# A change to a kernel

A Trainium2 kernel in Tile. Each change is traced through the code before it is run; then its result is given, and at the end why.

## The inputs

From the reference program:

~~~python
D_MODEL = 1024
BATCH = 1
SEQ = 512
DEPTH = 1
DEC_BATCH = 8
DEC_SEQ = 1
PAST_LEN = 4096
PAGE_SIZE = 128
D_CONV_A = D_MODEL
K_A = 3
EXPAND = 2
D_INNER = EXPAND * D_MODEL
HEAD_DIM = 64
N_HEADS = D_INNER // HEAD_DIM
N_GROUPS = 4
HEADS_PER_GROUP = N_HEADS // N_GROUPS
D_STATE = 128
K_B = 4
CHUNK = 128
D_XBC = D_INNER + 2 * N_GROUPS * D_STATE
D_FF = 4 * D_MODEL
EPS = 1e-6
_SECTION_WIDTHS = [D_CONV_A, D_CONV_A, D_CONV_A, D_INNER, D_XBC, N_HEADS, D_MODEL, D_MODEL]
SPLIT_POINTS = [int(v) for v in np.cumsum(_SECTION_WIDTHS)[:-1]]
D_IN_PROJ = int(sum(_SECTION_WIDTHS))
kernel_name = 'hybrid_shortconv_ssd_decoder_step'
_drawn_inputs = setup_inputs
def setup_inputs(seed: int = 0) -> dict:
    key = jax.random.key(seed)
    ks = jax.random.split(key, 32)
    f32 = jnp.float32
    def nrm(k, shape, scale):
        return jax.random.normal(k, shape, f32) * scale
    Ld = DEPTH
    dt0 = jnp.exp(jax.random.uniform(ks[10], (Ld, N_HEADS), f32, math.log(1e-3), math.log(1e-1)))
    return {
        'x_prompt': nrm(ks[0], (BATCH, SEQ, D_MODEL), 1.0),
        'x_sample': nrm(ks[1], (DEC_BATCH, DEC_SEQ, D_MODEL), 1.0),
        'c_prompt': nrm(ks[2], (BATCH, D_MODEL), 1.0),
        'c_sample': nrm(ks[3], (DEC_BATCH, D_MODEL), 1.0),
        'state_shortconv': nrm(ks[4], (Ld, DEC_BATCH, K_A - 1, D_CONV_A), 1.0),
        'state_ssm_conv': nrm(ks[5], (Ld, DEC_BATCH, K_B - 1, D_XBC), 1.0),
        'state_ssm': nrm(ks[6], (Ld, DEC_BATCH, N_HEADS, HEAD_DIM, D_STATE), 0.5),
        'w_ada': nrm(ks[7], (Ld, D_MODEL, 6 * D_MODEL), 0.5 * D_MODEL ** -0.5),
        'b_ada': nrm(ks[8], (Ld, 6 * D_MODEL), 0.02),
        'norm1_g': 1.0 + nrm(ks[9], (Ld, D_MODEL), 0.05),
        'w_in': nrm(ks[11], (Ld, D_MODEL, D_IN_PROJ), D_MODEL ** -0.5),
        'conv_a_w': nrm(ks[12], (Ld, K_A, D_CONV_A), K_A ** -0.5),
        'w_a_out': nrm(ks[13], (Ld, D_CONV_A, D_MODEL), D_CONV_A ** -0.5),
        'conv_b_w': nrm(ks[14], (Ld, K_B, D_XBC), K_B ** -0.5),
        'conv_b_b': nrm(ks[15], (Ld, D_XBC), 0.02),
        'dt_bias': dt0 + jnp.log(-jnp.expm1(-dt0)),
        'a_log': jnp.log(jax.random.uniform(ks[16], (Ld, N_HEADS), f32, 1.0, 16.0)),
        'd_skip': 1.0 + nrm(ks[17], (Ld, N_HEADS), 0.1),
        'ssm_norm_g': 1.0 + nrm(ks[18], (Ld, D_INNER), 0.05),
        'w_b_out': nrm(ks[19], (Ld, D_INNER, D_MODEL), D_INNER ** -0.5),
        'w_o': nrm(ks[20], (Ld, D_MODEL, D_MODEL), D_MODEL ** -0.5),
        'norm2_g': 1.0 + nrm(ks[21], (Ld, D_MODEL), 0.05),
        'w_mlp1': nrm(ks[22], (Ld, D_MODEL, D_FF), D_MODEL ** -0.5),
        'w_mlp2': nrm(ks[23], (Ld, D_FF, D_MODEL), D_FF ** -0.5),
        'norm_f_g': 1.0 + nrm(ks[24], (D_MODEL,), 0.05),
    }
def setup_inputs(seed=0):
    import zlib
    import numpy as np
    out = dict(_drawn_inputs(seed))
    spreads = {}
    factors = {'d_skip': 7.04, 'ssm_norm_g': 6.596, 'norm2_g': 3.544}
    for name, (base, spread) in spreads.items():
        noise = np.random.default_rng([zlib.crc32(name.encode()), seed]).standard_normal(out[name].shape)
        drawn = base * np.exp(spread * noise) if base else spread * noise
        out[name] = __import__('jax').numpy.asarray(drawn.astype(out[name].dtype))
    for name, factor in factors.items():
        out[name] = (out[name] * factor).astype(out[name].dtype)
    return out
~~~

## The kernel

This version passes the check below. Parts that the changes do not touch are left out, as marked.

~~~python
from contextlib import ExitStack
import concourse.bass as bass
import concourse.tile as tile
from concourse import mybir
from concourse._compat import with_exitstack
from concourse.masks import make_identity, make_upper_triangular
F32 = mybir.dt.float32
F32R = mybir.dt.float32r
BF16 = mybir.dt.bfloat16
AF = mybir.ActivationFunctionType
ALU = mybir.AluOpType
AX = mybir.AxisListType
PSUM = bass.MemoryType.PSUM
DRAM = bass.MemoryType.DRAM
P = 128
D = 1024
KT = D // P
NP = 512
NS = 8
T = NP + NS
TH = T // 2
PART = ((256, 520), (0, 256))
PART_C = ((2, 3, 4), (0, 1))
NC = NP // P
NPAIR = 16
NXB = 24
NFF = 32
SLOT = 530
NSLOT = 63
EPS = 1e-6
PLAN = {'silu': [5, 10],
 'decay': [12, 15],
 'decay_from': 2,
 'decay_load': 7,
 'mask': [14, 15],
 'tok': [12, 15],
 'state': [15, 21],
 'out': [19, 25],
 'bc_silu': [7, 7],
 'bc': [12, 12],
 'split': [3, 3],
 'evac': 0,
 'order': {'scan3': 2, 'scan2': 5, 'scan1': 5, 'scan_w': -2, 'scan_m': 5},
 'split2': [0, 1],
 'evac2': 1,
 'ada': [14, 41],
 'ada_load': 10,
 'prep': 6,
 'slice': 12,
 'slice_load': 8,
 'rows': 5,
 'rows_a': 56,
 'ya': 6,
 'square': 6,
 'scale': [25, 38, 46, 55],
 'rstd': 11,
 'rstd_s': 17,
 'dt': [1, 10, 13],
 'u3': 9,
 'make_u2': 6,
 'lo_u2': 4,
 'hm': [1, 3],
 'last': [0, 2]}
C_B, C_C, C_H, C_Z, C_X = 0, 1024, 2048, 3072, 5120
C_DT, C_GA, C_GB = 8192, 8224, 9248
@with_exitstack
def tile_hybrid_step(
    ctx: ExitStack,
    tc: tile.TileContext,
    x_prompt, x_sample, c_prompt, c_sample, state_shortconv, state_ssm_conv, state_ssm,
    w_ada, b_ada, norm1_g, w_in, conv_a_w, w_a_out, conv_b_w, conv_b_b, dt_bias, a_log,
    d_skip, ssm_norm_g, w_b_out, w_o, norm2_g, w_mlp1, w_mlp2, norm_f_g,
    y_prompt, y_sample, nsc_prompt, nbc_prompt, nss_prompt, nsc_sample, nbc_sample, nss_sample,
):
# ... lines 75 to 78 left out
    V, S, G, PE, SY = nc.vector, nc.scalar, nc.gpsimd, nc.tensor, nc.sync
    cp = ctx.enter_context(tc.tile_pool(name="cp", bufs=1))
    wp = ctx.enter_context(tc.tile_pool(name="wp", bufs=3))
    ap = ctx.enter_context(tc.tile_pool(name="ap", bufs=NSLOT))
    sp = ctx.enter_context(tc.tile_pool(name="sp", bufs=4))
    pp = ctx.enter_context(tc.tile_pool(name="pp", bufs=2, space=PSUM))
    dp = ctx.enter_context(tc.tile_pool(name="dp", bufs=1, space=DRAM))
# ... lines 86 to 88 left out
    uid = [0]
    def nm(s):
        uid[0] += 1
        return f"{s}_{uid[0]}"
    def const(shape, name, dtype=F32):
        return cp.tile(shape, dtype, name=name, tag=name)
    def act(name, dtype=F32):
        return ap.tile([P, SLOT], dtype, name=nm(name), tag="act", bufs=NSLOT)
    def pre(name):
        return ap.tile([P, SLOT], F32, name=nm(name), tag="pre", bufs=3)
    def small(shape, name):
        return sp.tile(shape, F32, name=nm(name), tag="small", bufs=4)
    def aux(name):
        return pp.tile([P, 512], F32, name=nm(name), tag="aux", bufs=4)
    def mmtile(name):
        return pp.tile([P, 2, 512], F32, name=nm(name), tag="mm", bufs=2)
    def halves(ap_):
        return ap_.rearrange("p (h c) -> p h c", h=2)
    def chunks(ap_):
        return ap_.rearrange("p (c q) -> p c q", c=NC)
    def tt(out, in0, in1, op):
        V.tensor_tensor(out=out, in0=in0, in1=in1, op=op)
    def stt(out, in0, scalar, in1, op0=ALU.mult, op1=ALU.add):
        V.scalar_tensor_tensor(out=out, in0=in0, scalar=scalar, in1=in1, op0=op0, op1=op1)
    def ts_(out, in0, s1, s2=None, op0=ALU.mult, op1=ALU.add):
        if s2 is None:
            V.tensor_scalar(out=out, in0=in0, scalar1=s1, scalar2=None, op0=op0)
        else:
            V.tensor_scalar(out=out, in0=in0, scalar1=s1, scalar2=s2, op0=op0, op1=op1)
    def a_copy(out, in_, func=AF.Copy, **kw):
        S.activation(out=out, in_=in_, func=func, **kw)
    def mm(out, lhsT, rhs, start=True, stop=True):
        PE.matmul(out, lhsT=lhsT, rhs=rhs, start=start, stop=stop)
    xa = {}
    def load_xa(c, h):
        xa[c, h] = t = act("xa")
        src = x_prompt[c * P:(c + 1) * P] if c < NC else x_sample
        SY.dma_start(out=t[0:P if c < NC else NS, 0:512], in_=src[:, h * 512:(h + 1) * 512])
# ... lines 127 to 129 left out
    SY.dma_start(out=cl[0:2, :], in_=c_prompt.rearrange("r (h n) -> (r h) n", h=2))
    SY.dma_start(out=cl[2:18, :], in_=c_sample.rearrange("r (h n) -> (r h) n", h=2))
# ... lines 132 to 149 left out
        G.dma_start(out=p1[r0:r0 + n * len(keys), :], in_=src)
# ... lines 151 to 153 left out
    G.dma_start(out=p2[0:96, :], in_=conv_b_w[0].rearrange("k (n p) -> (k n) p", p=P))
    ones = const([P, P], "ones")
    G.memset(ones, 1.0)
    tri = const([P, P], "tri")
    make_upper_triangular(nc, tri, val=1.0, diag=True)
    wdt = act("wdt")[:, 0:256].rearrange("p (k n) -> p k n", n=32)
    G.dma_start(out=wdt, in_=w_in[:, C_DT:C_DT + 32].rearrange("(k p) n -> p k n", p=P))
    bc_rows = state_ssm_conv[0].rearrange("b k (t p) -> (b k t) p", p=P)
    G.dma_start(out=pw1[:, 0:384].rearrange("r (g p) -> r g p", p=P),
                in_=bc_rows[0:384].rearrange("(g r) p -> r g p", r=P))
    G.dma_start(out=pw1[0:120, 384:512], in_=bc_rows[384:504])
    G.dma_start(out=stb[0:72, :], in_=bc_rows[504:576])
    G.dma_start(out=sta, in_=state_shortconv[0].rearrange("b k (t p) -> (b k t) p", p=P))
    bias_h = const([P, 32], "bias_h")
    G.dma_start(out=bias_h, in_=dt_bias.partition_broadcast(P).rearrange("q o h -> q (o h)"))
    alog_h = const([P, 32], "alog_h")
    G.dma_start(out=alog_h, in_=a_log.partition_broadcast(P).rearrange("q o h -> q (o h)"))
    dsk_h = const([P, 32], "dsk_h")
    G.dma_start(out=dsk_h, in_=d_skip.partition_broadcast(P).rearrange("q o h -> q (o h)"))
# ... lines 173 to 178 left out
    def load_ada(prms, blk):
        out = {}
        for kq in range(4):
            for prm in prms:
                c0 = D * prm + 256 * blk
                v = out[prm, kq] = act("wa")[:, 0:512].rearrange("p (k n) -> p k n", n=256)
                SY.dma_start(out=v, in_=w_ada[256 * kq:256 * kq + 256, c0:c0 + 256]
                             .rearrange("(k p) n -> p k n", p=P))
        return out
    def ada_block(wt, prms, blk, gkey=None):
# ... lines 189 to 193 left out
        ms = sp.tile([P, P], F32, name=nm("ms"), tag="ms", bufs=2)
        a_copy(ms, ps[:, 0:P])
        def rest():
            ps2 = aux("padt")
            PE.transpose(ps2[:, 0:P], ms, ident)
            view = ps2[:, 0:P].rearrange("p (j r) -> p j r", j=4)
            for i, prm in enumerate(prms):
                m = const([P, 2, 9], f"mod_{prm}_{blk}")
                tt(m, view[:, 2 * i:2 * i + 2, 0:9],
                   par("b_ada", 8 * prm + 2 * blk, 2).unsqueeze(2).to_broadcast([P, 2, 9]), ALU.add)
                if gkey and prm in (1, 4):
                    stt(m, m, 1.0, par(gkey, 2 * blk, 2).unsqueeze(2).to_broadcast([P, 2, 9]), ALU.add, ALU.mult)
                mod[prm, blk] = m
        return rest
    def mp(prm, k):
        return mod[prm, k // 2][:, k % 2, 0:1]
    def msm(prm, k):
        return mod[prm, k // 2][:, k % 2, 1:9]
    wins, tiles, splits, rests = [], {}, {}, []
    hooks, mid, end = {}, 1, 3
    mats = {"in": w_in, "a": w_a_out, "b": w_b_out, "o": w_o, "m1": w_mlp1, "m2": w_mlp2}
    def win(mat, r0, c0, i, xs, evac=None, first=True, last=True, n1=TH):
        wins.append(((mat, r0, c0), i, xs, evac, first, last, n1))
    def load_w(key):
        if key not in tiles:
            mat, r0, c0 = key
            t = wp.tile([P, KT, 256], F32, name=nm("wt"), tag="w", bufs=3)
            SY.dma_start(out=t, in_=mats[mat][r0:r0 + D, c0:c0 + 256].rearrange("(k p) n -> p k n", p=P))
            tiles[key] = t
    def load_half(key, kh):
        mat, r0, c0 = key
        if key not in tiles:
            tiles[key] = wp.tile([P, KT, 256], F32, name=nm("wt"), tag="w", bufs=3)
        SY.dma_start(out=tiles[key][:, 4 * kh:4 * kh + 4, :],
                     in_=mats[mat][r0 + 512 * kh:r0 + 512 * kh + 512, c0:c0 + 256].rearrange("(k p) n -> p k n", p=P))
    def split_half(n, kh):
        key, i = wins[n][0:2]
        if n not in splits:
            splits[n] = [wp.tile([P, KT, P], F32R, name=nm(x), tag=x, bufs=3) for x in ("wh", "wl")]
        (hi, lo), ks = splits[n], slice(4 * kh, 4 * kh + 4)
        src = tiles[key][:, ks, i * P:(i + 1) * P]
        a_copy(hi[:, ks], src)
        tt(lo[:, ks], src, hi.bitcast(F32)[:, ks], ALU.subtract)
    def split_w(n):
        key, i = wins[n][0:2]
        src = tiles[key][:, :, i * P:(i + 1) * P]
        hi = wp.tile([P, KT, P], F32R, name=nm("wh"), tag="wh", bufs=3)
        lo = wp.tile([P, KT, P], F32R, name=nm("wl"), tag="wl", bufs=3)
        a_copy(hi, src)
        splits[n] = (hi, lo)
        def rest():
            tt(lo, src, hi.bitcast(F32), ALU.subtract)
        rests.append(rest)
    def half(ps, h):
        return ps[h] if isinstance(ps, list) else ps[:, h, :]
    def product_part(ps, n, ks, h):
        hi, lo = splits[n]
        xs, first, last = wins[n][2](), *wins[n][4:6]
        c0, c1 = PART[h]
        for k in ks:
            xh, xl = xs[k]
            for i, (w_, x_) in enumerate(((hi, xh), (hi, xl), (lo, xh))):
                mm(ps[:, 0, 0:c1 - c0], w_[:, k, :], x_[:, c0:c1], first and k == 0 and i == 0,
                   last and k == KT - 1 and i == 2)
    def product(ps, n, ks):
        hi, lo = splits[n]
        xs, first, last, n1 = wins[n][2](), *wins[n][4:7]
        for k in ks:
            xh, xl = xs[k]
            for i, (w_, x_) in enumerate(((hi, xh), (hi, xl), (lo, xh))):
                for h in range(2):
                    nh = n1 if h else TH
                    mm(half(ps, h)[:, 0:nh], w_[:, k, :], x_[:, h * TH:h * TH + nh],
                       first and k == 0 and i == 0, last and k == KT - 1 and i == 2)
    def split(v, n=T):
        hi = act("hi", F32R)
        lo = act("lo", F32R)
        a_copy(hi[:, 0:n], v[:, 0:n])
        tt(lo[:, 0:n], v[:, 0:n], hi.bitcast(F32)[:, 0:n], ALU.subtract)
        return hi, lo
    def at(q, w, fn, *args):
        hooks.setdefault(4 * w + q, []).append((fn, args))
    def run(w, q):
        while 4 * w + q in hooks:
            for fn, args in sorted(hooks.pop(4 * w + q), key=lambda h: PLAN["order"].get(h[0].__name__, 0)):
                fn(*args)
    rst = const([P, 11, NXB], "rst")
# ... lines 281 to 286 left out
    ct, btok, cbm = {}, {}, {}
    ys = [None] * NPAIR
    def xbc_evac(ps, w, t):
        raw, cv = act("raw"), act("cv")
# ... lines 291 to 295 left out
        for k in (2, 1, 0):
            stt(cv[:, 3 - k:NP], raw[:, 0:NP - 3 + k], par2[:, 24 * k + t:24 * k + t + 1], cv[:, 3 - k:NP])
        V.tensor_copy(out=rst[:, :, t], in_=raw[:, NP - 3:T])
        xbc[t] = cv
        def finish():
            stt(cv[:, NP:T], raw[:, NP:T], par2[:, 72 + t:73 + t], pb[:, t, :])
            a_copy(cv[:, 0:T], cv[:, 0:T], AF.Silu)
            if t < 16:
                V.tensor_copy(out=xs_all[:, :, t], in_=cv[:, NP:T])
            else:
                g, dst = t % 4, bexp if t < 20 else cexp
                V.tensor_copy(out=dst[:, :, 4 * g:4 * g + 4], in_=cv[:, NP:T].unsqueeze(2).to_broadcast([P, NS, 4]))
        if t < 16:
            e = t % 2
# ... lines 310 to 315 left out
    def bc_group(g):
        bt, ct_ = xbc.pop(16 + g), xbc.pop(20 + g)
        pt, pcb = aux("pbt"), aux("pcb")
        for c in range(NC):
            cs = slice(c * P, (c + 1) * P)
            PE.transpose(pt[:, cs], bt[:, cs], ident)
            mm(pcb[:, cs], bt[:, cs], ct_[:, cs])
        btok[g], cbm[g], ct[g] = act("btok"), act("cbm"), ct_
        a_copy(btok[g][:, 0:NP], pt)
        a_copy(cbm[g][:, 0:NP], pcb)
    scan, acb = {}, {}
    ascr = dp.tile([32, NP], F32, name="ascr", tag="ascr")
    def load_decay(j):
        acb[j] = [act("acb")[:, 0:NP] for _ in range(2)]
        for h in range(2):
            SY.dma_start(out=acb[j][h], in_=ascr[2 * j + h].partition_broadcast(P))
    def scan_w(j):
        st = scan[j] = {}
        pab = acb.pop(j, None)
        if pab is None:
            pab = [aux("pab") for _ in range(2)]
            for h in range(2):
                mm(pab[h], selb[:, 2 * j + h:2 * j + h + 1].to_broadcast([96, P]), at3)
        e2 = st["e2"] = act("e2")
        segs = st["seg"] = [act("seg") for _ in range(2)]
        for h in range(2):
            hd, rows, sv = 2 * j + h, slice(64 * h, 64 * h + 64), chunks(segs[h][:, 0:NP])
            tt(sv, chunks(pab[h]), acs[:, :, hd:hd + 1].to_broadcast([P, NC, P]), ALU.subtract)
            G.affine_select(out=sv, in_=sv, pattern=[[0, NC], [1, P]], compare_op=ALU.is_ge, fill=-1e30,
                            base=0, channel_multiplier=-1)
            a_copy(e2[rows, 0:384], pab[h][rows, P:NP], AF.Exp)
        for h in range(2):
            a_copy(segs[h][:, 0:NP], segs[h][:, 0:NP], AF.Exp)
    def scan_m(j):
        for seg in scan[j]["seg"]:
            tt(seg[:, 0:NP], seg[:, 0:NP], cbm[j // 4][:, 0:NP], ALU.mult)
    def scan1(j):
        hv, xT_, st = slice(2 * j, 2 * j + 2), xbc[j], scan[j]
        ptx = aux("ptx")
        for c in range(NC):
            PE.transpose(ptx[:, c * P:(c + 1) * P], xT_[:, c * P:(c + 1) * P], ident)
        pv = ptx.rearrange("p (c h e) -> p c h e", c=NC, h=2)
        for key, f in (("xdec", dd), ("xdt", dtt)):
            st[key] = act(key)
            tt(st[key][:, 0:NP].rearrange("p (c h e) -> p c h e", c=NC, h=2), pv,
               f[:, 0:NC, hv].unsqueeze(3).to_broadcast([P, NC, 2, 64]), ALU.mult)
    def scan2(j):
        g, st = j // 4, scan[j]
        pst = aux("pst")
        for c in range(NC):
            cs = slice(c * P, (c + 1) * P)
            mm(pst[:, cs], btok[g][:, cs], st["xdec"][:, cs])
        hc = st["hc"] = act("hc")
        a_copy(hc[:, 0:P], pst[:, 0:P])
        for c in range(1, NC):
            for h in range(2):
                a = c * P + h * 64
                stt(hc[:, a:a + 64], hc[:, a - P:a - P + 64], cd[:, c, 2 * j + h:2 * j + h + 1], pst[:, a:a + 64])
    def scan3(j):
        g, st, xT_, sz = j // 4, scan.pop(j), xbc.pop(j), szt.pop(j)
        hc, e2 = st["hc"], st["e2"]
        pyd, pyo = aux("pyd"), aux("pyo")
        for c in range(NC):
            cs = slice(c * P, (c + 1) * P)
            for h in range(2):
                mm(pyd[64 * h:64 * h + 64, cs], st["xdt"][:, c * P + 64 * h:c * P + 64 * h + 64], st["seg"][h][:, cs])
        for c in range(1, NC):
            cs = slice(c * P, (c + 1) * P)
            mm(pyo[:, cs], hc[:, (c - 1) * P:c * P], ct[g][:, cs])
        PE.transpose(pyo[:, 0:P], hc[:, 3 * P:4 * P], ident)
        y = act("y")
        stt(y[:, 0:NP], xT_[:, 0:NP], dcol[:, j:j + 1], pyd)
        tt(e2[:, 0:384], pyo[:, P:NP], e2[:, 0:384], ALU.mult)
        hf = sp.tile([P, P], F32, name=nm("hf"), tag="hf", bufs=2)
        a_copy(hf, pyo[:, 0:P])
        tt(y[:, P:NP], y[:, P:NP], e2[:, 0:384], ALU.add)
        tt(y[:, 0:NP], y[:, 0:NP], sz[:, 0:NP], ALU.mult)
        ys[j] = y
        at(end, cur[0] + 1, lambda: SY.dma_start(
            out=nss_prompt[0, 0, 2 * j:2 * j + 2].rearrange("h p n -> (h p) n"), in_=hf))
    def z_evac(ps, w, j):
        t = act("sz")
        a_copy(halves(t[:, 0:T]), ps[:, :, 0:TH], AF.Silu)
        V.tensor_copy(out=szs[:, j, :], in_=t[:, NP:T])
        szt[j] = t
    cg, acv, ya, yah = {}, {}, {}, []
    def ac_evac(ps, w, k):
        cg[k] = act("cg")
        a_copy(halves(cg[k][:, 0:T]), ps[:, :, 0:TH])
    def ah_evac(ps, w, k):
        m, cv = act("m"), act("acv")
        tt(halves(m[:, 0:T]), ps[:, :, 0:TH], halves(cg.pop(k)[:, 0:T]), ALU.mult)
        acv[k] = cv
        def finish():
            a_copy(cv[:, 0:NP], m[:, 0:NP], AF.Copy, scale=par("ca2", k))
            for kk in (1, 0):
                stt(cv[:, 2 - kk:NP], m[:, 0:NP - 2 + kk], par(f"ca{kk}", k), cv[:, 2 - kk:NP])
            stt(cv[:, NP:T], m[:, NP:T], par("ca2", k), pa[:, k, :])
            V.tensor_copy(out=mst[:, :, k], in_=m[:, NP - 2:T])
        at(end, w + 1, finish)
    def ab_evac(ps, w, k):
        t = ya[k] = acv.pop(k)
        tt(halves(t[:, 0:T]), ps[:, :, 0:TH], halves(t[:, 0:T]), ALU.mult)
    smp = {}
    st_in = state_ssm[0].rearrange("b (j h) p n -> (b j) (h p n)", h=2)
    st_out = nss_sample[0].rearrange("b (j h) p n -> (b j) (h p n)", h=2)
    def sample_prep():
        swk = act("swk")
        smp["x"], smp["b"], smp["c"], smp["y"] = (swk[:, i * P:(i + 1) * P] for i in range(4))
        smp["dec"] = const([P, 2], "sdec")
        a_copy(smp["dec"], sdt[:, 1, :], AF.Exp)
        pq = aux("pq")
        for i, t in enumerate((xs_all, bexp, cexp)):
            PE.transpose(pq[:, i * P:(i + 1) * P], t.rearrange("p b j -> p (b j)"), ident)
        for h in range(2):
            ts_(smp["x"][:, h * 64:(h + 1) * 64], pq[:, h * 64:(h + 1) * 64], sdt[:, 0, h:h + 1])
        V.tensor_copy(out=smp["b"], in_=pq[:, P:2 * P])
        V.tensor_copy(out=smp["c"], in_=pq[:, 2 * P:3 * P])
    def sample_load(q):
        smp[q] = act("hn")
        SY.dma_start(out=smp[q][:, 0:512], in_=st_in[:, q * 512:(q + 1) * 512])
    def sample_slice(q):
        hn, t1 = smp.pop(q), act("t1")
        v3 = lambda t: t[:, 0:512].rearrange("p (e n) -> p e n", n=P)
        tt(v3(t1), smp["x"][:, 4 * q:4 * q + 4].unsqueeze(2).to_broadcast([P, 4, P]),
           smp["b"].unsqueeze(1).to_broadcast([P, 4, P]), ALU.mult)
        stt(hn[:, 0:512], hn[:, 0:512], smp["dec"][:, q // 16:q // 16 + 1], t1[:, 0:512])
        tt(v3(t1), v3(hn), smp["c"].unsqueeze(1).to_broadcast([P, 4, P]), ALU.mult)
        V.tensor_reduce(out=smp["y"][:, 4 * q:4 * q + 4], in_=v3(t1), op=ALU.add, axis=AX.X)
        at(end, cur[0] + 1, lambda: SY.dma_start(out=st_out[:, q * 512:(q + 1) * 512], in_=hn[:, 0:512]))
# ... lines 446 to 454 left out
        V.tensor_reduce(out=ysq, in_=yq.rearrange("p b (g j) -> p g b j", g=4), op=ALU.add, axis=AX.X)
# ... lines 456 to 459 left out
    def conv_states(t0):
        stg = act("stg")
        V.tensor_copy(out=stg[:, 0:88].rearrange("p (r t) -> p r t", t=8), in_=rst[:, :, t0:t0 + 8])
        at(end, cur[0], conv_rows, t0, stg)
    def conv_rows(t0, stg):
        pr = aux("pr")
        PE.transpose(pr[0:88, 0:P], stg[:, 0:88], ident)
        rt = act("rt")
        a_copy(rt[0:88, 0:P], pr[0:88, 0:P])
        def out():
            for r in range(11):
                dst = nbc_prompt[0, 0, r] if r < 3 else nbc_sample[0, r - 3, 2]
                SY.dma_start(out=dst[t0 * P:(t0 + 8) * P].rearrange("(t p) -> t p", p=P),
                             in_=rt[r * 8:r * 8 + 8, 0:P])
        at(end, cur[0] + 1, out)
    def conv_states_a():
        pr = aux("pr")
        PE.transpose(pr[0:80, 0:P], mst.rearrange("p r t -> p (r t)"), ident)
        rt = act("rt")
        a_copy(rt[0:80, 0:P], pr[0:80, 0:P])
        def out():
            for r in range(10):
                dst = nsc_prompt[0, 0, r] if r < 2 else nsc_sample[0, r - 2, 1]
                SY.dma_start(out=dst.rearrange("(t p) -> t p", p=P), in_=rt[r * 8:r * 8 + 8, 0:P])
            SY.dma_start(out=nbc_sample[0, :, 0:2, :], in_=state_ssm_conv[0, :, 1:3, :])
            SY.dma_start(out=nsc_sample[0, :, 0:1, :], in_=state_shortconv[0, :, 1:2, :])
        at(end, cur[0] + 1, out)
    def rstd_small(v, n, r, rows=P):
        q = small([P, n], "q")[0:rows]
        a_copy(r, v, AF.Sqrt)
        V.reciprocal(out=r, in_=r)
        stt(q, r, -0.5, r, ALU.mult, ALU.mult)
        tt(q, q, v, ALU.mult)
        stt(r, q, 1.5, r, ALU.add, ALU.mult)
    def row_means(sqs, inv, v, base=None, cs_=range(5)):
        n, pq = len(sqs), aux("pq")
        for i, sq in enumerate(sqs):
# ... lines 497 to 506 left out
    def rstd_rows(sqs, inv, r):
        v = small([P, 5 * len(sqs)], "v")
        V.memset(v, 1.0)
        row_means(sqs, inv, v)
        rstd_small(v, 5 * len(sqs), r)
    def spread(r, n, i, out):
        prb, prs = aux("prb"), aux("prs")
        for c in range(NC):
            mm(prb[:, c * P:(c + 1) * P], r[:, c * n + i:c * n + i + 1].to_broadcast([P, P]), ident)
        mm(prs[:, 0:NS], r[0:NS, NC * n + i:NC * n + i + 1].to_broadcast([NS, P]), ident[0:NS, 0:NS])
        a_copy(out[:, 0:NP], prb)
        V.tensor_copy(out=out[:, NP:T], in_=prs[:, 0:NS])
    def add_square(acc, t, first, n=T):
        d = acc if first else act("sqt")
        a_copy(d[:, 0:n], t[:, 0:n], AF.Square)
        if not first:
            tt(acc[:, 0:n], acc[:, 0:n], d[:, 0:n], ALU.add)
    grp = {}
    yn = [None] * NPAIR
    def norm_a(g, i):
        if i == 0:
            grp[g] = act("sq")
        for j in (4 * g + 2 * i, 4 * g + 2 * i + 1):
            add_square(grp[g], ys[j], j == 4 * g, NP)
    NR = 4 * T // 20
    rn, vn = const([NR, 20], "rn"), const([NR, 20], "vn")
    nscr = dp.tile([2, 4, T], F32, name="nscr", tag="nscr")
    def norm_r():
        ps, ps_s = aux("pn"), aux("pn")
        for cols, p in ((slice(0, NP), ps), (slice(NP, T), ps_s)):
            for g in range(4):
                mm(p[32 * g:32 * g + 32, 0:cols.stop - cols.start], ones[:, 0:32], grp[g][:, cols])
        vs = act("vs")
        ts_(vs[:, 0:NP], ps, 1.0 / 512, EPS)
        ts_(vs[:, NP:T], ps_s[:, 0:NS], 1.0 / 512, EPS)
        for g in range(4):
            SY.dma_start(out=nscr[0, g:g + 1], in_=vs[32 * g:32 * g + 1, 0:T])
        SY.dma_start(out=vn, in_=nscr[0].rearrange("g t -> (g t)").rearrange("(p n) -> p n", n=20))
    def norm_s():
        rstd_small(vn, 20, rn, NR)
        SY.dma_start(out=nscr[1].rearrange("g t -> (g t)").rearrange("(p n) -> p n", n=20), in_=rn)
        for g in range(4):
            grp[g] = act("rb")
            SY.dma_start(out=grp[g][:, 0:T], in_=nscr[1, g].partition_broadcast(P))
    def norm_c(g, i):
        for j in (4 * g + 2 * i, 4 * g + 2 * i + 1):
            y = ys[j]
            stt(y[:, 0:T], y[:, 0:T], par("ng", j), grp[g][:, 0:T], ALU.mult, ALU.mult)
            yn[j] = split(y)
    ma, gate, mg = {}, {}, []
    gscr = dp.tile([16, P, T], F32, name="gscr", tag="gscr")
    def g_evac(ps, w, k):
        sg = act("sg")
        a_copy(halves(sg[:, 0:T]), ps[:, :, 0:TH], AF.Sigmoid)
        at(end, w + 1, lambda: SY.dma_start(out=gscr[k], in_=sg[:, 0:T]))
    def load_gate(k):
        gate[k] = pre("sgr")
        SY.dma_start(out=gate[k][:, 0:T], in_=gscr[k])
    def ao_evac(ps, w, k):
        ma[k] = act("ma")
        tt(halves(ma[k][:, 0:T]), ps[:, :, 0:TH], halves(gate.pop(k)[:, 0:T]), ALU.mult)
    def bo_evac(ps, w, k):
        s = act("s")
        tt(halves(s[:, 0:T]), ps[:, :, 0:TH], halves(gate.pop(8 + k)[:, 0:T]), ALU.mult)
        tt(s[:, 0:T], s[:, 0:T], ma.pop(k)[:, 0:T], ALU.add)
        mg.append(split(s))
    x2, u2, u3 = [], [], []
    sq2 = {}
    def residual(x_, xo, ps, prm, o):
        t = small([P, NS], "rs")
        tt(t, ps[:, 1, NP - TH:TH], msm(prm, o), ALU.mult)
        tt(t, t, xo[:, NP:T], ALU.add)
        stt(halves(x_[:, 0:T]), ps[:, :, 0:TH], mp(prm, o), halves(xo[:, 0:T]))
        V.tensor_copy(out=x_[:, NP:T], in_=t)
    xrs = {}
    def load_x(k):
        xrs[k] = pre("xr")
        SY.dma_start(out=xrs[k][:, 0:T], in_=xscr[k])
# ... lines 585 to 591 left out
        V.tensor_copy(out=v[:, T:T + 9], in_=mod[3, k // 2][:, k % 2, :])
# ... lines 593 to 598 left out
    def norm2_r():
        rstd_rows([sq2[0]], 1.0 / D, rx)
    def norm2_b():
        sq2[1] = act("rb")
        spread(rx, 1, 0, sq2[1])
    hm = []
    def make_u2(k):
        us, v, hi = small([P, NS], "us"), act("v2"), act("hi", F32R)
        rb, x_ = sq2[1], x2[k]
        gt = G.tensor_tensor
        gt(out=us, in0=x_[:, NP:T], in1=rb[:, NP:T], op=ALU.mult)
        gt(out=us, in0=us, in1=msm(4, k), op=ALU.mult)
        gt(out=v[:, NP:T], in0=us, in1=msm(3, k), op=ALU.add)
        stt(v[:, 0:NP], x_[:, 0:NP], mp(4, k), rb[:, 0:NP], ALU.mult, ALU.mult)
        a_copy(hi[:, 0:NP], v[:, 0:NP], AF.Identity, bias=mp(3, k))
        a_copy(hi[:, NP:T], v[:, NP:T])
        u3.append((v, hi))
    def make_u2_lo(k):
        v, hi = u3[k]
        lo = act("lo", F32R)
        stt(lo[:, 0:NP], v[:, 0:NP], mp(3, k), hi.bitcast(F32)[:, 0:NP], ALU.add, ALU.subtract)
        G.tensor_tensor(out=lo[:, NP:T], in0=v[:, NP:T], in1=hi.bitcast(F32)[:, NP:T], op=ALU.subtract)
        u3[k] = hi, lo
# ... lines 622 to 629 left out
        V.tensor_copy(out=sh, in_=ps[:, 1, TH:TH + 9])
# ... lines 631 to 634 left out
    def m1_square(r):
        hi, lo = act("hi", F32R), act("lo", F32R)
        tt(r[:, 0:T], r[:, 0:T], r[:, 0:T], ALU.mult)
        a_copy(hi[:, 0:T], r[:, 0:T])
        at(PLAN["hm"][1], cur[0], m1_lo, r, hi, lo)
    def m1_lo(r, hi, lo):
        tt(lo[:, 0:T], r[:, 0:T], hi.bitcast(F32)[:, 0:T], ALU.subtract)
        hm.append((hi, lo))
    gbc = []
    def load_g():
        for h in range(2):
            gbc.append(pre("gbc"))
            SY.dma_start(out=gbc[h][:, 0:512], in_=norm_f_g[h * 512:(h + 1) * 512].partition_broadcast(P))
    yo = [[None, None] for _ in range(5)]
    def m2_evac(ps, w, o, half):
        residual(x2[o], x2[o], ps, 5, o)
        if half:
            if o == 0:
                sqf.insert(0, act("sqf"))
            add_square(sqf[0], x2[o], o == 0)
            if o == KT - 2:
                V.memset(vf, 1.0)
                at(end, w + 1, row_means, sqf, 1.0 / D, vf)
            at(mid, w + 1, finish_tile, o)
# ... lines 659 to 661 left out
    def last_evac(ps, h):
        o, (c0, c1) = KT - 1, PART[h]
        x_ = x2[o]
        stt(x_[:, c0:min(c1, NP)], ps[:, 0, 0:min(c1, NP) - c0], mp(5, o), x_[:, c0:min(c1, NP)])
        if not h:
            t = small([P, NS], "rs")
            tt(t, ps[:, 0, NP - c0:T - c0], msm(5, o), ALU.mult)
            tt(x_[:, NP:T], t, x_[:, NP:T], ALU.add)
            sqf.insert(0, act("sqf"))
        a_copy(sqf[0][:, c0:c1], x_[:, c0:c1], AF.Square)
    def last_rstd(h):
        cs = PART_C[h]
        row_means(sqf[0:1], 1.0 / D, vf, vf, cs)
        a, b = cs[0], cs[-1] + 1
        rstd_small(vf[:, a:b], b - a, rf[:, a:b])
    def last_out(h):
        for c in PART_C[h]:
            n = P if c < NC else NS
            for g in range(2):
                t = yo[c][g][0:n, 0:512]
                if g == 0:
                    ts_(t, t, rf[0:n, c:c + 1])
                else:
                    a_copy(t, t, AF.Copy, scale=rf[0:n, c:c + 1])
                dst = y_prompt[0, c * P:(c + 1) * P] if c < NC else y_sample.rearrange("b l d -> (b l) d")
                SY.dma_start(out=dst[:, g * 512:(g + 1) * 512], in_=t)
    def finish_tile(o, cs=range(5)):
        h, i = o // 4, o % 4
        if i == 0:
            for c in range(5):
                yo[c][h] = act("yo")
        pt, pts = aux("pt"), aux("pts")
        for c in cs:
            if c < NC:
# ... lines 696 to 700 left out
            src = pt[:, c * P:(c + 1) * P] if c < NC else pts[0:NS, 0:P]
            tt(yo[c][h][0:n, i * P:(i + 1) * P], src, gbc[h][0:n, i * P:(i + 1) * P], ALU.mult)
    u = []
    U = lambda: u
    def in_pair(c0, evac, *keys):
        for i in range(2):
            win("in", 0, c0, i, U, lambda ps, w, i=i: evac(ps, w, keys[i]))
    def bc_pairs(g):
        in_pair(C_X + 2048 + g * P, xbc_evac, 16 + g, 17 + g)
        in_pair(C_X + 2560 + g * P, xbc_evac, 20 + g, 21 + g)
    for i in range(8):
        if i % 4 == 0:
            bc_pairs(i // 2)
        for e in range(2):
            at(PLAN["decay"][e], len(wins), scan_w, 2 * i + e)
            if 2 * i + e >= PLAN["decay_from"]:
                at(PLAN["decay"][e] - PLAN["decay_load"], len(wins), load_decay, 2 * i + e)
            at(PLAN["mask"][e], len(wins), scan_m, 2 * i + e)
        in_pair(C_X + 256 * i, xbc_evac, 2 * i, 2 * i + 1)
        in_pair(C_Z + 256 * i, z_evac, 2 * i, 2 * i + 1)
    W_A = len(wins)
    for q in range(4):
        for c0, evac in ((C_C, ac_evac), (C_H, ah_evac), (C_B, ab_evac)):
            in_pair(c0 + 256 * q, evac, 2 * q, 2 * q + 1)
    W_GA = len(wins)
    for q in range(4):
        in_pair(C_GA + 256 * q, g_evac, 2 * q, 2 * q + 1)
    W_GB = len(wins)
    for q in range(4):
        in_pair(C_GB + 256 * q, g_evac, 8 + 2 * q, 9 + 2 * q)
    W_AO = len(wins)
    for k in range(KT):
        win("a", 0, 256 * (k // 2), k % 2, lambda: yah, lambda ps, w, k=k: ao_evac(ps, w, k))
    W_BO = len(wins)
    for k in range(KT):
        for a in range(2):
            win("b", D * a, 256 * (k // 2), k % 2, lambda a=a: yn[8 * a:8 * a + 8],
                (lambda ps, w, k=k: bo_evac(ps, w, k)) if a else None, a == 0, a == 1)
    W_WO = len(wins)
    for k in range(KT):
        win("o", 0, 256 * (k // 2), k % 2, lambda: mg, lambda ps, w, k=k: wo_evac(ps, w, k))
    W_M = len(wins)
    W_U3 = W_M + PLAN["u3"]
    for hf_ in range(2):
        for q in range(16):
            late = len(wins) >= W_U3
            win("m1", 0, 2048 * hf_ + 256 * (q // 2), q % 2, lambda v=u3 if late else u2: v, m1_evac,
                n1=TH if late else SLOT - TH)
        for k in range(KT):
            for a in range(2):
                win("m2", 2048 * hf_ + D * a, 256 * (k // 2), k % 2, lambda a=a, h=hf_: hm[16 * h + 8 * a:16 * h + 8 * a + 8],
                    (lambda ps, w, k=k, h=hf_: m2_evac(ps, w, k, h)) if a else None, a == 0, a == 1)
    NW = len(wins)
    def split_ya(k):
        yah.append(split(ya.pop(k)))
    ada_w = {}
    def ada_load(prms, k):
        ada_w[prms, k] = []
        for prm in prms:
            for i in range(2):
                t = act("wa")
                SY.dma_start(out=t[:, 0:512], in_=w_ada[k * P:(k + 1) * P, D * prm + 512 * i:D * prm + 512 * i + 512])
                ada_w[prms, k].append(t)
    def ada_step(prms, k):
        if k == 0:
            ada_w[prms] = aux("pada")
        ps = ada_w[prms]
        for j, t in enumerate(ada_w.pop((prms, k))):
            mm(ps[32 * j:32 * j + 32, :], cT[:, k, :], t[:, 0:512], k == 0, k == KT - 1)
        if k == KT - 1:
            ms = act("ms")
            a_copy(ms[:, 0:512], ps)
            at(mid, cur[0] + 1, ada_finish, prms, ms)
# ... lines 774 to 823 left out
    def loads_to(n):
        while state["load"] < len(load_order) and firsts[load_order[state["load"]]] <= n:
            load_w(load_order[state["load"]])
            state["load"] += 1
    def splits_to(n, whole=True):
        while state["split"] < NW and state["split"] <= n:
            split_w(state["split"])
            state["split"] += 1
        while whole and rests:
            rests.pop(0)()
# ... lines 834 to 845 left out
    def x_square(c, h):
        n = P if c < NC else NS
        a_copy(junk[0:n, 0:512], xa[c, h][0:n, 0:512], AF.Square, accum_out=ssq[0:n, c, h:h + 1])
# ... lines 849 to 856 left out
    def x_tile(k):
        px = aux("px")
        for c in range(NC):
            PE.transpose(px[:, c * P:(c + 1) * P], xa[c, k // 4][:, (k % 4) * P:(k % 4 + 1) * P], ident)
        xT.append(act("xT"))
        V.tensor_copy(out=xT[k][:, 0:NP], in_=px)
# ... lines 863 to 865 left out
    for k in range(4):
        x_tile(k)
    pc = aux("pc")
    for k in range(4):
        PE.transpose(pc[:, k * 32:k * 32 + 18], cl[:, k * P:(k + 1) * P], ident[0:18, 0:18])
    V.tensor_copy(out=cT[:, :, 0:9].rearrange("p (h k) r -> p k r h", h=2),
                  in_=pc[:, 0:P].rearrange("p (k x) -> p k x", x=32)[:, :, 0:18].rearrange("p k (r h) -> p k r h", h=2))
    pxs = aux("pxs")
    for k in range(KT):
        PE.transpose(pxs[:, k * NS:(k + 1) * NS], xa[4, k // 4][0:NS, (k % 4) * P:(k % 4 + 1) * P],
                     ident[0:NS, 0:NS])
    V.tensor_copy(out=xss, in_=pxs[:, 0:KT * NS].rearrange("p (k n) -> p k n", n=NS))
    for k in range(4, 6):
        x_tile(k)
    def par(key, i, n=1):
        return par1[:, P1[key] + i:P1[key] + i + n]
    ssum = const([P, 5], "ssum")
    tt(ssum, ssq[:, :, 0], ssq[:, :, 1], ALU.add)
    rst1 = const([P, 5], "rst1")
    ts_(ssum, ssum, 1.0 / D, EPS)
    rstd_small(ssum, 5, rst1)
    for k in range(6, KT):
        x_tile(k)
    prb, prs = aux("prb"), aux("prs")
    for c in range(NC):
        mm(prb[:, c * P:(c + 1) * P], rst1[:, c:c + 1].to_broadcast([P, P]), ident)
    mm(prs[:, 0:NS], rst1[0:NS, 4:5].to_broadcast([NS, P]), ident[0:NS, 0:NS])
    rb1 = act("rb1")
    xns = const([P, KT, NS], "xns")
    V.tensor_copy(out=rb1[:, 0:NP], in_=prb)
    tt(xns, xss, prs[:, 0:NS].unsqueeze(1).to_broadcast([P, KT, NS]), ALU.mult)
    for k in range(KT):
        V.tensor_copy(out=xT[k][:, NP:T], in_=xss[:, k, :])
    sel = const([96, 32], "sel")
    selb = const([96, 32], "selb", BF16)
    for q in range(3):
        V.tensor_copy(out=sel[32 * q:32 * q + 32, :], in_=ident[32 * q:32 * q + 32, 32 * q:32 * q + 32])
    V.tensor_copy(out=selb, in_=sel)
    ppar = aux("ppar")
    PE.transpose(ppar[:, 0:P], p1, ident)
    PE.transpose(ppar[:, P:P + 96], p2[0:96, :], ident[0:96, 0:96])
    V.tensor_copy(out=par1, in_=ppar[:, 0:P])
    V.tensor_copy(out=par2, in_=ppar[:, P:P + 96])
    xr = []
    def norm_x(b):
        for k in range(2 * b, 2 * b + 2):
            xr.append(act("xr"))
            tt(xr[k][:, 0:NP], xT[k][:, 0:NP], rb1[:, 0:NP], ALU.mult)
    def make_u(b):
        us = small([P, 2, NS], "us")
        vs = [act("v") for _ in range(2)]
        for i in range(2):
            k = 2 * b + i
            hi, lo = act("hi", F32R), act("lo", F32R)
            a_copy(hi[:, 0:NP], xr[k][:, 0:NP], AF.Identity, scale=mp(1, k), bias=mp(0, k))
            ts_(vs[i][:, 0:NP], xr[k][:, 0:NP], mp(1, k), mp(0, k))
            if i == 0:
                tt(us, xns[:, 2 * b:2 * b + 2, :], mod[1, b][:, :, 1:9], ALU.mult)
                tt(us, us, mod[0, b][:, :, 1:9], ALU.add)
            a_copy(hi[:, NP:T], us[:, i, :])
            tt(lo[:, 0:NP], vs[i][:, 0:NP], hi.bitcast(F32)[:, 0:NP], ALU.subtract)
            tt(lo[:, NP:T], us[:, i, :], hi.bitcast(F32)[:, NP:T], ALU.subtract)
            u.append((hi, lo))
    pb = const([P, NXB, NS], "pb")
    pa = const([P, KT, NS], "pa")
    def cached_rows():
        ps, ps1 = aux("pcs"), aux("pcs")
        for g in range(4):
            n = P if g < 3 else 120
# ... lines 935 to 942 left out
        for k in range(3):
            w_ = par2[:, 24 * k:24 * k + 24].unsqueeze(1)
            dst = tmp if k else pbv
            tt(dst[:, 0:7, :], v7[:, :, k, :], w_.to_broadcast([P, 7, NXB]), ALU.mult)
            tt(dst[:, 7:8, :], v1[:, :, k, :], w_, ALU.mult)
            if k:
                tt(pbv, pbv, tmp, ALU.add)
        tt(pbv, pbv, par("cbb", 0, 24).unsqueeze(1).to_broadcast([P, NS, NXB]), ALU.add)
        tmp = tmp[:, :, 0:KT]
        for k in range(2):
            tt(tmp if k else pav, va[:, :, k, :], par(f"ca{k}", 0, 8).unsqueeze(1).to_broadcast([P, NS, KT]), ALU.mult)
        tt(pav, pav, tmp, ALU.add)
    xscr = dp.tile([KT, P, T], F32, name="xscr", tag="xscr")
    start_ps = [mmtile("ps"), mmtile("ps"), [aux("ps") for _ in range(2)]]
    def start_product(n, b):
        product(start_ps[n], n, (2 * b, 2 * b + 1))
    def start_ada(b):
        return ada_block(ada_w.pop((A1, b)), A1, b, "n1")
    def keep_warm(n):
        pw = aux("pw")
        for _ in range(n):
            mm(pw[:, 0:P], ident, ident)
    norm_x(0)
    for n in range(2):
# ... lines 967 to 981 left out
    for b in range(1, 4):
        start_product(0, b)
        rest = start_ada(b + 1) if b < 3 else None
        start_product(1, b)
        if rest:
# ... lines 987 to 992 left out
    for k in range(KT):
        SY.dma_start(out=xscr[k], in_=xT[k][:, 0:T])
    for i in range(2):
        src = wdt[:, 4 * i:4 * i + 4, :]
        a_copy(wd[i][:, :, 0:32], src)
        tt(wd[i][:, :, 32:64], src, wd[i].bitcast(F32)[:, :, 0:32], ALU.subtract)
    pdt = [aux("pdt") for _ in range(2)]
    for k in range(KT):
        for i in range(2):
            for h in range(2):
                mm(pdt[h][:, 0:TH], wd[k // 4][:, k % 4, :], u[k][i][:, h * TH:(h + 1) * TH],
                   k == 0 and i == 0, k == KT - 1 and i == 1)
    dcol = const([P, NPAIR], "dcol")
    V.tensor_copy(out=dcol[0:64, :], in_=dsk_h[0:64, 0:32:2])
    V.tensor_copy(out=dcol[64:P, :], in_=dsk_h[64:P, 1:32:2])
    NH = 160
    dtf = dtt.rearrange("p c h -> p (c h)")
    da = const([P, 5, 32], "da")
    acs = const([P, NC, 32], "acs")
    dd = const([P, NC, 32], "dd")
    cd = const([P, NC, 32], "cd")
    at3 = const([96, 512], "at3", BF16)
    sdt = const([P, 2, 2], "sdt")
    dsb = act("dsb")
    def dt_a():
        for h in range(2):
            a_copy(dsb[0:64, h * TH:(h + 1) * TH], pdt[h][0:64, 0:TH])
    def dt_b():
        pdd = aux("pdd")
        for c in range(5):
            n = P if c < NC else NS
            mm(pdd[0:n, c * 32:(c + 1) * 32], dsb[0:64, c * P:c * P + n], sel[0:64, :])
        tt(dtt[:, 0:NC, :], pdd[:, 0:P].rearrange("p (c h) -> p c h", h=32),
           bias_h.unsqueeze(1).to_broadcast([P, NC, 32]), ALU.add)
        tt(dtt[0:NS, NC, :], pdd[0:NS, P:NH], bias_h[0:NS, :], ALU.add)
        sm = act("sm")
        e_, s_, q_ = (sm[:, i * NH:(i + 1) * NH] for i in range(3))
        na = const([P, 32], "na")
        smp["na"], smp["e"] = na, e_
        a_copy(e_, dtf, AF.Abs)
        a_copy(e_, e_, AF.Exp, scale=-1.0)
        a_copy(na, alog_h, AF.Exp)
        ts_(s_, e_, 1.0, 2.0)
        V.reciprocal(out=s_, in_=s_)
        ts_(na, na, -1.0)
        gt = G.tensor_tensor
        gt(out=s_, in0=s_, in1=e_, op=ALU.mult)
        gt(out=q_, in0=s_, in1=s_, op=ALU.mult)
        G.tensor_scalar(out=e_, in0=q_, scalar1=2.0 / 17, scalar2=2.0 / 15, op0=ALU.mult, op1=ALU.add)
        for d in (13, 11, 9, 7, 5, 3, 1):
            gt(out=e_, in0=e_, in1=q_, op=ALU.mult)
            G.tensor_scalar(out=e_, in0=e_, scalar1=2.0 / d, scalar2=None, op0=ALU.add)
        gt(out=e_, in0=e_, in1=s_, op=ALU.mult)
    def dt_b2():
        na, e_ = smp.pop("na"), smp.pop("e")
        stt(dtf, dtf, 0.0, e_, ALU.max, ALU.add)
        tt(da, dtt, na.unsqueeze(1).to_broadcast([P, 5, 32]), ALU.mult)
        da3 = act("da3")[:, 0:384].rearrange("p (c r h) -> p c r h", r=3, h=32)
        V.tensor_copy(out=da3, in_=da[:, 0:NC, :].unsqueeze(2).to_broadcast([P, NC, 3, 32]))
        smp["da3"] = da3
        dscr = dp.tile([2, NS, 32], F32, name="dscr", tag="dscr")
        SY.dma_start(out=dscr[0], in_=dtt[0:NS, NC, :])
        SY.dma_start(out=dscr[1], in_=da[0:NS, NC, :])
        for i in range(2):
            SY.dma_start(out=sdt[:, i, :], in_=dscr[i].rearrange("b (j h) -> (b j) h", h=2))
    def dt_c():
        pac, pat3 = aux("pac"), aux("pat3")
        da_ = da[:, 0:NC, :].rearrange("p c h -> p (c h)")
        mm(pac[:, 0:P], tri, da_)
        mm(pac[:, P:2 * P], ones, da_)
        da3 = smp.pop("da3")
        for c in range(NC):
            mm(pat3[0:96, c * P:(c + 1) * P], da3[:, c].rearrange("p r h -> p (r h)"), tri)
        acf, ddf = acs.rearrange("p c h -> p (c h)"), dd.rearrange("p c h -> p (c h)")
        a_copy(acf, pac[:, 0:P])
        tt(ddf, pac[:, P:2 * P], acf, ALU.subtract)
        a_copy(ddf, ddf, AF.Exp)
        tt(ddf, ddf, dtf[:, 0:P], ALU.mult)
        a_copy(cd.rearrange("p c h -> p (c h)"), pac[:, P:2 * P], AF.Exp)
        a0, a1 = (act("a3")[0:96, 0:512] for _ in range(2))
        b0, b1 = (ap.tile([96, 512], BF16, name=nm("b3"), tag="act", bufs=NSLOT) for _ in range(2))
        a_copy(b0, pat3[0:96, :])
        at_ = act("at")
        a_copy(at_[0:32, 0:NP], pat3[0:32, :])
        SY.dma_start(out=ascr, in_=at_[0:32, 0:NP])
        tt(a0, pat3[0:96, :], b0, ALU.subtract)
        a_copy(b1, a0)
        tt(a1, a0, b1, ALU.subtract)
        V.tensor_copy(out=at3[0:32, :], in_=b0[0:32, :])
        V.tensor_copy(out=at3[32:64, :], in_=b1[32:64, :])
        V.tensor_copy(out=at3[64:96, :], in_=a1[64:96, :])
    for q, f in zip(PLAN["dt"], (dt_b, dt_b2, dt_c)):
        at(q, 3, f)
    ps_of = dict(enumerate(start_ps))
    for n in range(2):
        wins[n][3](ps_of.pop(n), n)
        splits_to(3 + n)
    dt_a()
    for n in range(3, NW - 2):
        cur[0] = n
        loads_to(n + 6)
        early = n < 40
        for q in range(4):
            if q == (1 if n == W_M + 1 else PLAN["evac" if early else "evac2"]) and wins[n - 1][3]:
                wins[n - 1][3](ps_of.pop(n - 1), n - 1)
            if q in PLAN["split" if early else "split2"]:
                splits_to(n + 2, q == PLAN["split" if early else "split2"][1])
            if q == 0:
                ps_of[n] = mmtile("ps") if wins[n][4] else ps_of.pop(n - 1)
            product(ps_of[n], n, (2 * q, 2 * q + 1))
            for w in ([2, 3] if n == 3 and q == mid else [1, 2, 3] if n == 3 and q == end else [n]):
                run(w, q)
    cur[0] = NW - 2
    splits_to(NW - 1)
    wins[NW - 3][3](ps_of.pop(NW - 3), NW - 3)
    for h in range(2):
        ps = mmtile("ps")
# ... lines 1110 to 1122 left out
_INS = ['x_prompt', 'x_sample', 'c_prompt', 'c_sample', 'state_shortconv', 'state_ssm_conv', 'state_ssm',
        'w_ada', 'b_ada', 'norm1_g', 'w_in', 'conv_a_w', 'w_a_out', 'conv_b_w', 'conv_b_b', 'dt_bias', 'a_log',
        'd_skip', 'ssm_norm_g', 'w_b_out', 'w_o', 'norm2_g', 'w_mlp1', 'w_mlp2', 'norm_f_g']
_OUTS = [((1, 512, 1024), 'float32'), ((8, 1, 1024), 'float32'), ((1, 1, 2, 1024), 'float32'),
         ((1, 1, 3, 3072), 'float32'), ((1, 1, 32, 64, 128), 'float32'), ((1, 8, 2, 1024), 'float32'),
         ((1, 8, 3, 3072), 'float32'), ((1, 8, 32, 64, 128), 'float32')]
def kernel(**inputs):
    import numpy as _np
    import concourse.bacc as _bacc
    import concourse.tile as _tile
    from concourse import mybir as _mybir
    from concourse.bass_utils import run_bass_kernel_spmd as _run
    nc = _bacc.Bacc("TRN2", target_bir_lowering=False, num_devices=1)
    arrays, args = {}, []
    for name in _INS:
        a = _np.ascontiguousarray(inputs[name])
        arrays[f"in_{name}_dram"] = a
        args.append(nc.dram_tensor(f"in_{name}_dram", a.shape, _mybir.dt.from_np(a.dtype), kind="ExternalInput").ap())
    for i, (shape, dtype) in enumerate(_OUTS):
        dt = _mybir.dt.from_np(_np.dtype(dtype))
        args.append(nc.dram_tensor(f"out_{i}_dram", shape, dt, kind="ExternalOutput").ap())
# ... lines 1144 to 1148 left out
~~~

## The check

Each version is built for the chip and then run in the instruction-level simulator with its race detector on. The run must end, and the outputs must be finite and agree with the reference within bounds. A version can fail by a data race, a semaphore race, a deadlock, NaN or inf, wrong values, a read of memory that it has not written, or a refusal by the build. The simulator fills memory that was never written with NaN and refuses most reads of bytes that still belong to an earlier tile. Tile gives a tile its slot at its first write; tiles of one tag take their slots in the order in which the code first writes them, while other ready work may be reordered; a deadlock over slots is found when the kernel is built.

## Change 1, to the kernel above

~~~diff
--- before.py
+++ after.py
@@ -30,8 +30,7 @@
 EPS = 1e-6
 PLAN = {'silu': [5, 10],
  'decay': [12, 15],
- 'decay_from': 2,
- 'decay_load': 7,
+ 'decay_load': 5,
  'mask': [14, 15],
  'tok': [12, 15],
  'state': [15, 21],
@@ -55,7 +54,7 @@
  'scale': [25, 38, 46, 55],
  'rstd': 11,
  'rstd_s': 17,
- 'dt': [1, 10, 13],
+ 'dt': [1, 3, 10],
  'u3': 9,
  'make_u2': 6,
  'lo_u2': 4,
@@ -331,11 +330,7 @@
             SY.dma_start(out=acb[j][h], in_=ascr[2 * j + h].partition_broadcast(P))
     def scan_w(j):
         st = scan[j] = {}
-        pab = acb.pop(j, None)
-        if pab is None:
-            pab = [aux("pab") for _ in range(2)]
-            for h in range(2):
-                mm(pab[h], selb[:, 2 * j + h:2 * j + h + 1].to_broadcast([96, P]), at3)
+        pab = acb.pop(j)
         e2 = st["e2"] = act("e2")
         segs = st["seg"] = [act("seg") for _ in range(2)]
         for h in range(2):
@@ -713,8 +708,7 @@
             bc_pairs(i // 2)
         for e in range(2):
             at(PLAN["decay"][e], len(wins), scan_w, 2 * i + e)
-            if 2 * i + e >= PLAN["decay_from"]:
-                at(PLAN["decay"][e] - PLAN["decay_load"], len(wins), load_decay, 2 * i + e)
+            at(PLAN["decay"][e] - PLAN["decay_load"], len(wins), load_decay, 2 * i + e)
             at(PLAN["mask"][e], len(wins), scan_m, 2 * i + e)
         in_pair(C_X + 256 * i, xbc_evac, 2 * i, 2 * i + 1)
         in_pair(C_Z + 256 * i, z_evac, 2 * i, 2 * i + 1)
@@ -897,10 +891,8 @@
     for k in range(KT):
         V.tensor_copy(out=xT[k][:, NP:T], in_=xss[:, k, :])
     sel = const([96, 32], "sel")
-    selb = const([96, 32], "selb", BF16)
     for q in range(3):
         V.tensor_copy(out=sel[32 * q:32 * q + 32, :], in_=ident[32 * q:32 * q + 32, 32 * q:32 * q + 32])
-    V.tensor_copy(out=selb, in_=sel)
     ppar = aux("ppar")
     PE.transpose(ppar[:, 0:P], p1, ident)
     PE.transpose(ppar[:, P:P + 96], p2[0:96, :], ident[0:96, 0:96])
@@ -1011,7 +1003,6 @@
     acs = const([P, NC, 32], "acs")
     dd = const([P, NC, 32], "dd")
     cd = const([P, NC, 32], "cd")
-    at3 = const([96, 512], "at3", BF16)
     sdt = const([P, 2, 2], "sdt")
     dsb = act("dsb")
     def dt_a():
@@ -1028,59 +1019,44 @@
         sm = act("sm")
         e_, s_, q_ = (sm[:, i * NH:(i + 1) * NH] for i in range(3))
         na = const([P, 32], "na")
-        smp["na"], smp["e"] = na, e_
+        smp["na"], smp["e"], smp["s"], smp["q"] = na, e_, s_, q_
         a_copy(e_, dtf, AF.Abs)
         a_copy(e_, e_, AF.Exp, scale=-1.0)
         a_copy(na, alog_h, AF.Exp)
         ts_(s_, e_, 1.0, 2.0)
         V.reciprocal(out=s_, in_=s_)
         ts_(na, na, -1.0)
-        gt = G.tensor_tensor
-        gt(out=s_, in0=s_, in1=e_, op=ALU.mult)
-        gt(out=q_, in0=s_, in1=s_, op=ALU.mult)
-        G.tensor_scalar(out=e_, in0=q_, scalar1=2.0 / 17, scalar2=2.0 / 15, op0=ALU.mult, op1=ALU.add)
-        for d in (13, 11, 9, 7, 5, 3, 1):
-            gt(out=e_, in0=e_, in1=q_, op=ALU.mult)
-            G.tensor_scalar(out=e_, in0=e_, scalar1=2.0 / d, scalar2=None, op0=ALU.add)
-        gt(out=e_, in0=e_, in1=s_, op=ALU.mult)
     def dt_b2():
-        na, e_ = smp.pop("na"), smp.pop("e")
+        na, e_, s_, q_ = (smp.pop(x) for x in ("na", "e", "s", "q"))
+        tt(s_, s_, e_, ALU.mult)
+        tt(q_, s_, s_, ALU.mult)
+        ts_(e_, q_, 2.0 / 17)
+        for d in (15, 13, 11, 9, 7, 5, 3):
+            stt(e_, e_, 2.0 / d, q_, ALU.add, ALU.mult)
+        stt(e_, e_, 2.0, s_, ALU.add, ALU.mult)
         stt(dtf, dtf, 0.0, e_, ALU.max, ALU.add)
         tt(da, dtt, na.unsqueeze(1).to_broadcast([P, 5, 32]), ALU.mult)
-        da3 = act("da3")[:, 0:384].rearrange("p (c r h) -> p c r h", r=3, h=32)
-        V.tensor_copy(out=da3, in_=da[:, 0:NC, :].unsqueeze(2).to_broadcast([P, NC, 3, 32]))
-        smp["da3"] = da3
         dscr = dp.tile([2, NS, 32], F32, name="dscr", tag="dscr")
         SY.dma_start(out=dscr[0], in_=dtt[0:NS, NC, :])
         SY.dma_start(out=dscr[1], in_=da[0:NS, NC, :])
         for i in range(2):
             SY.dma_start(out=sdt[:, i, :], in_=dscr[i].rearrange("b (j h) -> (b j) h", h=2))
     def dt_c():
-        pac, pat3 = aux("pac"), aux("pat3")
+        pac, pat = aux("pac"), aux("pat")
         da_ = da[:, 0:NC, :].rearrange("p c h -> p (c h)")
         mm(pac[:, 0:P], tri, da_)
         mm(pac[:, P:2 * P], ones, da_)
-        da3 = smp.pop("da3")
         for c in range(NC):
-            mm(pat3[0:96, c * P:(c + 1) * P], da3[:, c].rearrange("p r h -> p (r h)"), tri)
+            mm(pat[0:32, c * P:(c + 1) * P], da[:, c, :], tri)
+        at_ = act("at")
+        a_copy(at_[0:32, 0:NP], pat[0:32, :])
+        SY.dma_start(out=ascr, in_=at_[0:32, 0:NP])
         acf, ddf = acs.rearrange("p c h -> p (c h)"), dd.rearrange("p c h -> p (c h)")
         a_copy(acf, pac[:, 0:P])
         tt(ddf, pac[:, P:2 * P], acf, ALU.subtract)
         a_copy(ddf, ddf, AF.Exp)
         tt(ddf, ddf, dtf[:, 0:P], ALU.mult)
         a_copy(cd.rearrange("p c h -> p (c h)"), pac[:, P:2 * P], AF.Exp)
-        a0, a1 = (act("a3")[0:96, 0:512] for _ in range(2))
-        b0, b1 = (ap.tile([96, 512], BF16, name=nm("b3"), tag="act", bufs=NSLOT) for _ in range(2))
-        a_copy(b0, pat3[0:96, :])
-        at_ = act("at")
-        a_copy(at_[0:32, 0:NP], pat3[0:32, :])
-        SY.dma_start(out=ascr, in_=at_[0:32, 0:NP])
-        tt(a0, pat3[0:96, :], b0, ALU.subtract)
-        a_copy(b1, a0)
-        tt(a1, a0, b1, ALU.subtract)
-        V.tensor_copy(out=at3[0:32, :], in_=b0[0:32, :])
-        V.tensor_copy(out=at3[32:64, :], in_=b1[32:64, :])
-        V.tensor_copy(out=at3[64:96, :], in_=a1[64:96, :])
     for q, f in zip(PLAN["dt"], (dt_b, dt_b2, dt_c)):
         at(q, 3, f)
     ps_of = dict(enumerate(start_ps))
~~~

### Trace

1. Hunks in order.
   - PLAN: `decay_from` is deleted, `decay_load` goes 7 to 5, and `dt` goes `[1, 10, 13]` to `[1, 3, 10]`. These are hook positions only.
   - `scan_w`: the PSUM fallback (two `aux` tiles, `selb`, `at3`) goes, and `acb.pop(j)` loses its default.
   - Window builder: `load_decay` is hooked for every j, so j = 0, 1 gain two `act` tiles each.
   - `selb` and `at3` constants go.
   - `dt_b`/`dt_b2`: the log series moves from GpSimd to Vector and into `dt_b2`, with `s_`, `q_` passed through `smp`; `da3` goes.
   - `dt_c`: `pat3[0:96]` becomes `pat[0:32]`, with `da[:, c, :]` stationary; the `at_` copy and `ascr` store come earlier; the bf16 three-way split and its four `act` tiles go.

2. Hook times. `at` stores under `4 * w + q`. The dt hooks use w = 3, so `dt_b` is at 13 (window 3, q 1), `dt_b2` at 15 (window 3, q 3) and `dt_c` at 22 (window 5, q 2). For i = 0, `bc_pairs(0)` appends four windows first, so `len(wins)` is 4. `load_decay(0)` is at 16 + 12 - 5 = 23, `load_decay(1)` at 16 + 15 - 5 = 26, `scan_w(0)` at 28 and `scan_w(1)` at 31. Thus `ascr` is written in key 22 and first read in key 23. The margin is one key, but the order is right.

3. Are those keys really run? The loop starts at n = 3. With n = 3, q = 1 the list is `[2, 3]`, which runs key 13. With q = 3 the list is `[1, 2, 3]`, which runs key 15. Window 5 runs q = 2 and then q = 3 by `run(n, q)`. All are met, in that order.

4. Can `acb.pop(j)` raise? A middle trip: i = 4 appends four more windows by `bc_pairs(2)`. Before that, i = 0..3 gave 4 + 16 = 20 windows, so `len(wins)` is 24. `load_decay(8)` is at 96 + 7 = 103 and `scan_w(8)` at 108. Last trip, i = 7: `len(wins)` is 36, with `load_decay(15)` at 144 + 10 = 154 and `scan_w(15)` at 159. Each load is five keys before its pop under the same j, and the sort inside one key never has to choose between them. Closed.

5. Who writes `ascr` before the read? `a_copy(at_[0:32, 0:NP], pat[0:32, :])`, then `SY.dma_start(out=ascr, in_=at_[0:32, 0:NP])`, then `in_=ascr[2 * j + h].partition_broadcast(P)`. Both DMAs are on the SP queue. The Trainium skill's DMA page states that a DMA reading what an earlier DMA wrote is not ordered by the shared queue, only by a wait on the first one's completion semaphore. `ascr` is a tile of the DRAM pool `dp`, so its write and read are tracked accesses and the wait is generated. Row indices 0..3 for j = 0, 1 lie in the 32 rows, all of which are written. Closed by the tile pool that owns `ascr`.

6. Values of `pat`. Before, the stationary operand was `da` repeated three times, 96 columns; rows 0..31 of the output were `da[:, c, h]` against `tri`. Now `da[:, c, :]` is [128, 32] fp32, the moving operand `tri` is [128, 128], and the output is [32, 128] at partition 0. Four chunks fill 512 fp32, one 2 KiB bank. Each chunk is a complete group with start and stop true. A later start clears bits, not data, on that bank, and no chunk accumulates afterwards, so the four results remain. The ScalarE read covers only partitions 0..31, which were written.

7. `scan_w` for j = 0, 1. `pab[h]` is now [128, 512] in SBUF, every partition carrying the same row. `chunks(pab[h])` against the broadcast `acs` gives the same difference as the selector matmul did, without the bf16 sum. `pab[h][rows, P:NP]` for rows 64..127 reads loaded bytes. Both Vector inputs start at partition 0, so the differing-quadrant condition is not met.

8. The series. Old: e = (2/17)q + 2/15, then e·q + 2/d for d = 13 down to 1, then times s. New: `ts_(e_, q_, 2.0 / 17)`, then `(e + 2/d) * q` for d = 15 down to 3, then `(e + 2) * s`. First trip: ((2/17)q + 2/15)q. Last trip, d = 3, ends in (… + 2/3)q. Then adding 2, which is 2/1, and multiplying by s gives the same polynomial. The operand roles fit `stt(out, in0, scalar, in1, op0, op1)` with op0 add and op1 mult. Closed.

9. Names and lifetimes. `dt_b` sets `smp` "na", "e", "s", "q"; `dt_b2` pops all four. `sample_load` uses integer keys, so the string "q" does not collide. `s_` holds 1/(e + 2) when `dt_b2` multiplies it by `e_`, as before. `sm` is `act("sm")`, [128, 530]; three slices of 160 columns fit. It lives for two keys now rather than nine. The in-place Vector writes cover identical element ranges, and the Vector-to-Vector reads get generated waits, since the Vector page warns that the drain alone does not protect them.

10. Is anything read before the earlier `dt_c` has its sources? `da`, written in key 15, precedes key 22; `dtf` is final in key 15. `dd`, `cd` and `acs` are now written at 22 rather than 25, while `scan_w` reads `acs` at 28. Earlier writing cannot take data from those readers. `sdt` also comes earlier.

11. Slots of `act`, 63 in all. Could four more tiles jam it? They are live at most from key 23 to 31. The exact total cannot be formed because `cached_rows` and `xbc_evac` are partly left out. The same region loses `da3`, two `a3` and two `b3`. For j ≥ 2 the loads move two keys later, so each pair of slots is held for a shorter span. The readers of an `acb` tile are all in its own `scan_w`, which first writes `e2` and `seg`, the pattern already used for j ≥ 2.

12. `aux`, four banks: `dt_c` still takes two, both finished within the function, and `scan_w` no longer takes any. Window 2's two `aux` tiles are evacuated at n = 3, q = 0, before key 22. On the SP queue, `load_decay(0)` waits for the `ascr` store, whose producers precede it and need only `da`, `tri`, `ones` and free `aux` banks; no weight load queued behind it is needed. No cycle appears.

13. Removed names: `selb`, `at3`, `da3` and `decay_from` have no remaining printed reader. `sel` stays for `dt_b`. The local `gt` went with its uses in `dt_b`.

14. Forecast: no fault is found. The riskiest new access is the read of `ascr` at key 23, one key after its store; it closes by `SY.dma_start(out=ascr, in_=at_[0:32, 0:NP])` preceding it at key 22 on a tracked tile. The residual risk is the slot total of step 11.

Verdict before the run: it passes the check (chance of passing: 94 in 100).

### Result

The version passed the check. It also gave the right result on a Trainium2 chip.

## Why change 1 passed

A near version produced NaN or inf:

~~~text
NonfiniteError: ascr_147 has 65536 nan elements, 100%
~~~

From that version to this one:

~~~diff
--- before.py
+++ after.py
@@ -55,5 +55,5 @@
  'rstd': 11,
  'rstd_s': 17,
- 'dt': [1, 4, 11],
+ 'dt': [1, 3, 10],
  'u3': 9,
  'make_u2': 6,
~~~

The version holds because each piece of `ascr` is stored before the first load of it is issued. Now that j = 0 and 1 also read it, that order had little room. `at` files hooks under `4 * w + q`, and `load_decay(0)` sits at 16 + 12 - 5 = 23. With `'dt': [1, 3, 10]`, `dt_c` runs at 12 + 10 = 22, and its `SY.dma_start(out=ascr, in_=at_[0:32, 0:NP])` comes one key earlier. Tile then sees a read after a write on a pool tile and orders the two DMAs.

The near version's `[1, 4, 11]` puts `dt_c` at 23, the same key. `run` sorts by `PLAN["order"].get(..., 0)`; neither function is listed, and Python's sort is stable, so registration order decides. `load_decay` is registered in the window loop, `dt_c` later in `for q, f in zip(PLAN["dt"], ...)`. The load is therefore written first and reads DRAM that nothing has filled. The message names `ascr`, and 65536 is 128 × 512, one broadcast row read into 128 partitions: all NaN.

The deciding rule is Tile's: it takes the dependencies on a tile from the order in which the code writes the accesses, so a write written later cannot go before a read written earlier. The kernel before the change had `dt_c` at 25 and its first load, j = 2, at key 32 + 12 - 7 = 37.

The trace in hindsight. One sentence of step 12 is too narrow: the producers of the `ascr` store also need an `act` slot, which `at_ = act("at")` takes, so they do not need only `da`, `tri`, `ones` and free `aux` banks. Step 2 decided it: `dt_c` at 22, `load_decay(0)` at 23, "The margin is one key, but the order is right". Step 5 added the wait that the tracked tile brings. The trace did not ask what happens at a margin of zero, where the stable sort puts the load first; the near version's message shows it. Step 11 left the slot total open, with `cached_rows` and `xbc_evac` partly left out; the pass settles that doubt for the build. The series of step 8 also recounts to the same polynomial.

To carry over. When hooks are rescheduled and a DRAM scratch tile gains earlier readers, compute the keys of its store and of the first load, and if they tie, read off the sort and the registration order.
